# A change to a kernel

A Trainium2 kernel in Tile. Each change is traced through the code before it is run; then its result is given, and at the end why.

## The inputs

From the reference program:

~~~python
D_MODEL = 1024
BATCH = 1
SEQ = 256
DEPTH = 1
MIX_WIDTH = D_MODEL
HEAD_DIM = 64
A_WIDTH = D_MODEL // 4
B_WIDTH = D_MODEL // 2
C_WIDTH = D_MODEL // 4
A_HEADS = A_WIDTH // HEAD_DIM
B_HEADS = B_WIDTH // HEAD_DIM
C_GROUPS = C_WIDTH // HEAD_DIM
IN_COLS = 2 * A_WIDTH + 3 * B_WIDTH + 2 * C_WIDTH
CHUNK = 128
MOBA_BLOCK = 256
MOBA_TOPK = 3
Q_BLK = 64
CONV_WIDTH = 31
MEM_LEN = 256
X_HEADS = 4
X_HEAD_DIM = D_MODEL // X_HEADS
D_FF = 4 * D_MODEL
EPS = 1e-6
DEPTH_2 = 2
N_MIXERS = 3
GRID_W = 64
Q_BLOCK = 128
D_FF_2 = 2816
FFN_RES = 0.5
DIFF_HEAD_DIM = 64
DIFF_HEADS = D_MODEL // (2 * DIFF_HEAD_DIM)
ROPE_THETA = 500000.0
ROPE_DIMS = DIFF_HEAD_DIM // 4
NA_HEAD_DIM = 64
NA_HEADS = D_MODEL // NA_HEAD_DIM
NA_WIN_H = 8
NA_WIN_W = 16
GQA_HEAD_DIM = 64
GQA_Q_HEADS = D_MODEL // GQA_HEAD_DIM
GQA_KV_HEADS = GQA_Q_HEADS // 4
AXIAL_THETA = 10000.0
N_A = len(range(0, DEPTH_2, N_MIXERS))
N_B = len(range(1, DEPTH_2, N_MIXERS))
_drawn_inputs = setup_inputs
def setup_inputs(seed=0):
    out = dict(first_inputs(seed))
    for name, value in second_inputs(seed + 1).items():
        if name != "x":
            out[name + "_2"] = value
    return out
def setup_inputs(seed=0):
    import zlib
    import numpy as np
    out = dict(_drawn_inputs(seed))
    spreads = {}
    factors = {'gate_ln_g': 10.465,
     'gate_ln_b': 21.841,
     'b_s': 16.519,
     'conv_gn_b': 12.221,
     'na_rpb_2': 5.675,
     'b_dw': 3.172,
     'conv_gn_g': 2.922,
     'diff_lambda_2': 2.835}
    for name, (base, spread) in spreads.items():
        noise = np.random.default_rng([zlib.crc32(name.encode()), seed]).standard_normal(out[name].shape)
        drawn = base * np.exp(spread * noise) if base else spread * noise
        out[name] = __import__('jax').numpy.asarray(drawn.astype(out[name].dtype))
    for name, factor in factors.items():
        out[name] = (out[name] * factor).astype(out[name].dtype)
    return out
~~~

## The kernel

This version passes the check below. Parts that the changes do not touch are left out, as marked.

~~~python
import math
from contextlib import ExitStack, contextmanager
import numpy as np
import concourse.bass as bass
import concourse.tile as tile
from concourse import mybir
F32 = mybir.dt.float32
F32R = mybir.dt.float32r
AF = mybir.ActivationFunctionType
ALU = mybir.AluOpType
AX = mybir.AxisListType
SEQ = 256
D = 1024
KT = 8
EPS = 1e-6
BIG = 1e30
LAM_INIT = 0.8 - 0.6 * math.exp(-0.3 * 0)
LATE = 300
SIDE_TAPS = 6
PHASES = ["mix", "cross", "rffn", "s00", "diff", "s01", "s10", "na", "s11"]
GAINS = {
    "mix": (("pre_mix_g", 0), ("post_mix_g", 0), 1.0),
    "cross": (("pre_x_g", 0), ("post_x_g", 0), 1.0),
    "rffn": (("pre_ffn_g", 0), ("post_ffn_g", 0), 1.0),
    "s00": (("norm_g_2", 0, 0), ("norm_g_2", 0, 1), 0.5),
    "diff": (("norm_g_2", 0, 2), ("norm_g_2", 0, 3), 1.0),
    "s01": (("norm_g_2", 0, 4), ("norm_g_2", 0, 5), 0.5),
    "s10": (("norm_g_2", 1, 0), ("norm_g_2", 1, 1), 0.5),
    "na": (("norm_g_2", 1, 2), ("norm_g_2", 1, 3), 1.0),
    "s11": (("norm_g_2", 1, 4), ("norm_g_2", 1, 5), 0.5),
}
GAIN_ROWS = [("mem_g", 0)] + [GAINS[p][j] for p in PHASES for j in (0, 1)]
SWIGLU = {
    "s00": ("ffn1_wg_2", "ffn1_wu_2", "ffn1_wd_2", 0),
    "s01": ("ffn2_wg_2", "ffn2_wu_2", "ffn2_wd_2", 0),
    "s10": ("ffn1_wg_2", "ffn1_wu_2", "ffn1_wd_2", 1),
    "s11": ("ffn2_wg_2", "ffn2_wu_2", "ffn2_wd_2", 1),
}
def rows(name, k, c0=0, n=1024, idx=0):
    return ((name, idx, k, c0, n),)
def cols(name, c0, idx=0):
    return tuple((name, idx, k, c0, 128) for k in range(KT))
class Slots:
    def __init__(self, pool, name, n):
        self.pool, self.name = pool, name
        self.free = [f"{name}{i}" for i in range(n)]
        self.held = {}
        self.low = n
        self.count = 0
    def get(self, shape, dtype=F32):
        tag = self.free.pop(0)
        self.low = min(self.low, len(self.free))
        self.count += 1
        t = self.pool.tile(shape, dtype, name=f"{tag}_{self.count}", tag=tag, bufs=1)
        self.held[id(t)] = (t, tag)
        return t
    def put(self, *ts):
        for t in ts:
            self.free.append(self.held.pop(id(t))[1])
class Kernel:
    def __init__(self, ctx, tc, aps, specs, out, phases):
        self.tc, self.nc, self.aps, self.out = tc, tc.nc, aps, out
        self.specs, self.phases = specs, phases
        nc = self.nc
        con = ctx.enter_context(tc.tile_pool(name="con", bufs=1))
        big = ctx.enter_context(tc.tile_pool(name="big", bufs=1))
        psum = ctx.enter_context(tc.tile_pool(name="psum", bufs=1, space=bass.MemoryType.PSUM))
        self.con = con
        self.stat = ctx.enter_context(tc.tile_pool(name="stat", bufs=12))
        self.RAW = Slots(big, "raw", 4)
        self.WHL = Slots(big, "whl", 11)
        self.L = Slots(big, "big", 6)
        self.S = Slots(big, "sml", 19)
        self.B = Slots(psum, "bank", 8)
        self.x = con.tile([128, 2, D], F32, name="x")
        self.ident = con.tile([128, 128], F32, name="ident")
        self.mhalf = con.tile([128, 16], F32, name="mhalf")
        nc.vector.memset(self.mhalf, -0.5)
        self.klo = [con.tile([128, 2, SEQ], F32R, name=f"klo{i}") for i in range(3)]
        for t in self.klo:
            nc.gpsimd.memset(t[64:128, 0].bitcast(F32), 0.0)
            nc.gpsimd.memset(t[0:64, 1].bitcast(F32), 0.0)
        self.n_klo = 0
        self.n_dma = self.n_split = self.n_use = 0
        self.ready = {}
        self.flip = 0
        self.bg = []
        self.pend = None
        self.half_done = []
    def w_dma(self, most=1 << 30):
        while self.n_dma < min(len(self.specs), most) and self.RAW.free:
            t = self.RAW.get([128, 1024])
            self.nc.sync.dma_start(out=t, in_=self.aps["w"][self.n_dma])
            self.ready[self.n_dma] = t
            self.n_dma += 1
    def w_hi(self, n=1):
        for _ in range(n):
            i = self.n_split
            if i >= self.n_dma or not self.WHL.free:
                return
            raw = self.ready[i]
            t = self.WHL.get([128, 2, 1024], F32R)
            with self.later_by(LATE):
                self.nc.scalar.activation(out=t[:, 0], in_=raw, func=AF.Copy)
            self.half_done.append((i, raw, t))
            self.n_split += 1
    def w_lo(self):
        for i, raw, t in self.half_done:
            with self.later_by(LATE):
                self.nc.vector.tensor_sub(out=t[:, 1], in0=raw, in1=t[:, 0].bitcast(F32))
            self.RAW.put(raw)
            self.ready[i] = t
        self.half_done = []
        self.w_dma()
    @contextmanager
    def later_by(self, n):
        was = self.tc.cur_priority
        self.tc.cur_priority = was + n
        yield
        self.tc.cur_priority = was + 1
    def pump(self, n=1):
        for _ in range(n):
            self.w_hi()
            self.w_lo()
        self.background(3)
    def background(self, n):
        for _ in range(min(n, len(self.bg))):
            self.bg.pop(0)()
    def W(self, spec):
        assert self.specs[self.n_use] == spec, (self.n_use, self.specs[self.n_use], spec)
        self.w_lo()
        self.w_dma()
        while self.n_split <= self.n_use:
            was = self.n_split
            self.w_hi()
            self.w_lo()
            assert self.n_split > was, "no room for a weight piece"
        t = self.ready.pop(self.n_use)
        self.n_use += 1
        return t
    def done(self, p):
        self.WHL.put(p)
        self.pump(2 if len(self.WHL.free) > 2 else 1)
    def st(self, n=1):
        return self.stat.tile([128, 16], F32, name="st", tag="st")[:, :n]
    def mm3(self, out, ah, al, bh, bl, first, last):
        mm = self.nc.tensor.matmul
        mm(out, lhsT=ah, rhs=bh, start=first, stop=False)
        mm(out, lhsT=ah, rhs=bl, start=False, stop=False)
        mm(out, lhsT=al, rhs=bh, start=False, stop=last)
    def hilo(self, hi, lo, src):
        self.nc.scalar.activation(out=hi, in_=src, func=AF.Copy)
        self.nc.vector.tensor_sub(out=lo, in0=src, in1=hi.bitcast(F32))
    def table(self, func):
        self.nc.scalar.activation(out=self.st(), in_=self.mhalf[:, 0:1], func=func)
    def evac(self, out, src):
        self.flip ^= 1
        if self.flip:
            self.nc.scalar.activation(out=out, in_=src, func=AF.Copy)
        else:
            self.nc.vector.tensor_copy(out=out, in_=src)
    def rsqrt(self, out, ms, scale=None):
        n = ms.shape[-1]
        t = self.st(n)
        if scale is None:
            self.nc.gpsimd.tensor_scalar(out=t, in0=ms, scalar1=EPS, scalar2=None, op0=ALU.add)
        else:
            self.nc.gpsimd.tensor_scalar(
                out=t, in0=ms, scalar1=scale, scalar2=EPS, op0=ALU.mult, op1=ALU.add
            )
        self.nc.gpsimd.tensor_tensor(out=out, in0=t, in1=self.mhalf[:, :n], op=ALU.pow)
    def rsqrt2(self, out, a, b):
        t = self.st()
        self.nc.gpsimd.tensor_scalar(
            out=t, in0=a, scalar1=b, scalar2=EPS, op0=ALU.add, op1=ALU.add
        )
        self.nc.gpsimd.tensor_tensor(out=out, in0=t, in1=self.mhalf[:, :1], op=ALU.pow)
    def load_gain(self, row):
        g = []
        for j in range(2):
            t = self.S.get([128, 512])
            self.nc.sync.dma_start(out=t, in_=self.aps["gains"][GAIN_ROWS.index(row), :, 512 * j : 512 * j + 512])
            g.append(t)
        return g
    def gains_for(self, ph):
        i = self.phases.index(ph)
        self.post_g = self.load_gain(GAINS[ph][1])
        self.pre_g = self.load_gain(GAINS[self.phases[i + 1]][0]) if i + 1 < len(self.phases) else None
    def pre_vec(self, half, ss, gain, src=None):
        nc = self.nc
        src = self.x if src is None else src
        r = self.st()
        self.rsqrt2(r, ss[:, 0:1], ss[:, 1:2])
        h = []
        for j in range(2):
# ... lines 196 to 199 left out
            )
            h.append(t)
        return h
    def squares(self, half, src=None):
        src = self.x if src is None else src
        ss = self.st(2)
        junk = self.S.get([128, 512])
        for j in range(2):
            self.nc.scalar.activation(
                out=junk, in_=src[:, half, 512 * j : 512 * j + 512], func=AF.Square,
                scale=1.0 / 32, accum_out=ss[:, j : j + 1],
            )
        self.S.put(junk)
        return ss
    def chain(self, half, acc, factor, dst):
        nc = self.nc
        ss, s2 = self.st(2), self.st(2)
        r = self.st()
        yg = []
        for j in range(2):
            t = self.S.get([128, 512])
            yg.append(t)
            junk = self.S.get([128, 512])
            nc.scalar.activation(
                out=junk, in_=acc[j], func=AF.Square, scale=1.0 / 32, accum_out=ss[:, j : j + 1]
            )
            nc.vector.scalar_tensor_tensor(
# ... lines 227 to 234 left out
        for j in range(2):
            xs = self.x[:, half, 512 * j : 512 * j + 512]
            nc.vector.scalar_tensor_tensor(
                out=xs, in0=yg[j], scalar=r, in1=xs, op0=ALU.mult, op1=ALU.add
            )
            if self.pre_g is None:
                nc.sync.dma_start(
                    out=self.out[128 * half : 128 * half + 128, 512 * j : 512 * j + 512], in_=xs
                )
            else:
                nc.scalar.activation(
                    out=yg[j], in_=xs, func=AF.Square, scale=1.0 / 32, accum_out=s2[:, j : j + 1]
                )
        self.S.put(*yg)
        if half:
            self.S.put(*self.post_g)
        self.w_lo()
        if self.pre_g is None:
            return
        yield
# ... lines 255 to 257 left out
        yield
        if not dst:
            dst.extend(self.new_feat())
        for j in range(2):
# ... lines 262 to 264 left out
    def to_feat(self, half, h, dst):
        for j in range(2):
            self.feat4(half, h[j], dst[j])
        self.S.put(*h)
    def feat4(self, half, src, dst, n=4, k0=0):
        b = self.B.get([128, 512])
        for c in range(n):
            self.nc.tensor.transpose(b[:, 128 * c : 128 * c + 128], src[:, 128 * c : 128 * c + 128], self.ident)
        s = b[:, : 128 * n].rearrange("p (k t) -> p k t", k=n)
        sl = slice(128 * half, 128 * half + 128)
        self.hilo(dst[:, k0 : k0 + n, 0, sl], dst[:, k0 : k0 + n, 1, sl], s)
        self.B.put(b)
    def feat_both(self, src, dst, n, k0):
        b = self.B.get([128, 512])
        for c in range(n):
            for half in range(2):
                o = 256 * c + 128 * half
                self.nc.tensor.transpose(b[:, o : o + 128], src(half)[:, 128 * c : 128 * c + 128], self.ident)
        s = b[:, : 256 * n].rearrange("p (k t) -> p k t", k=n)
        self.hilo(dst[:, k0 : k0 + n, 0], dst[:, k0 : k0 + n, 1], s)
        self.B.put(b)
    def new_feat(self):
        return [self.L.get([128, 4, 2, SEQ], F32R) for _ in range(2)]
    def kt(self, ft, k, half=None):
        t = ft[k // 4]
        sl = slice(0, SEQ) if half is None else slice(128 * half, 128 * half + 128)
        return t[:, k % 4, 0, sl], t[:, k % 4, 1, sl]
    def tok_piece(self, acc, lhs, p, first, last):
        for j in range(2):
            self.tok_half(acc, lhs, p, j, first, last)
    def tok_half(self, acc, lhs, p, j, first, last):
        c = slice(512 * j, 512 * j + 512)
        self.mm3(acc[j], lhs[0], lhs[1], p[:, 0, c], p[:, 1, c], first, last)
    def feat_cols(self, out, p, ft):
        for k in range(KT):
            c = slice(128 * k, 128 * k + 128)
            xh, xl = self.kt(ft, k)
            self.mm3(out, p[:, 0, c], p[:, 1, c], xh, xl, k == 0, k == KT - 1)
    def feat_wide(self, out, p, ft):
        mm = self.nc.tensor.matmul
        for k in range(KT):
            c = slice(128 * k, 128 * k + 128)
            x = ft[k // 4][:, k % 4].rearrange("p a t -> p (a t)")
            if k < KT - 1:
                mm(out, lhsT=p[:, 0, c], rhs=x, start=k == 0, stop=False)
            mm(out[:, :SEQ], lhsT=p[:, 1, c], rhs=x[:, :SEQ], start=False, stop=False)
            if k == KT - 1:
                mm(out, lhsT=p[:, 0, c], rhs=x, start=False, stop=True)
    def add_parts(self, out, b):
        self.nc.scalar.activation(out=out, in_=b[:, SEQ:], func=AF.Copy)
        self.nc.vector.tensor_tensor(out=out, in0=out, in1=b[:, :SEQ], op=ALU.add)
        self.B.put(b)
    def piece_pass(self, acc, x, p, part, first, last):
        for j in range(2):
            c = slice(512 * j, 512 * j + 512)
            self.nc.tensor.matmul(acc[j], lhsT=x, rhs=p[:, part, c], start=first, stop=last)
    def xstage(self, ft, specs, each, mid=None, early=None):
        ps = []
        for half in range(2):
# ... lines 324 to 343 left out
    def step(self):
        if self.pend is not None:
            next(self.pend, None)
# ... lines 347 to 359 left out
        for n, (first, lhs, get, after) in enumerate(lag1):
# ... lines 361 to 374 left out
    def later(self, spec):
        cell = []
        def get():
            if not cell:
                cell.append(self.W(spec))
            return cell[0]
        return get
    def ffn(self, ph, ft):
# ... lines 383 to 395 left out
        plan, LAG = self.ffn_plan(nf, nch, relu)
        hid = {}
        tok = {}
        def hid_of(f):
            if f // 4 not in hid:
                hid[f // 4] = self.L.get([128, 4, 2, SEQ], F32R)
            return hid[f // 4]
        def each(half, b):
            ts = []
            if relu:
# ... lines 406 to 418 left out
        def chunk(half):
            for j, t in enumerate(tok[half]):
                self.feat4(half, t, hid_of(4 * j))
                self.S.put(t)
# ... lines 423 to 469 left out
    def hk(self, hid, f, half):
        t = hid[f // 4]
        sl = slice(128 * half, 128 * half + 128)
        return t[:, f % 4, 0, sl], t[:, f % 4, 1, sl]
    @staticmethod
    def ffn_plan(nf, nch, relu):
        LAG = 7
        step = 2 if relu else 1
        ups = [list(range(f, f + step)) for f in range(nch, nf, step)]
        plan, d = [], 0
# ... lines 480 to 490 left out
        rest = list(range(d, total))
        if rest:
            plan.append(([], rest))
        return plan, LAG
    def values(self, ft, specs, mid=None):
        v = self.L.get([128, 2, D])
        def each(half, acc):
            for j in range(2):
                self.evac(v[:, half, 512 * j : 512 * j + 512], acc[j])
            self.B.put(*acc)
        self.xstage(ft, specs, each, mid)
        return v
    def value_parts(self, ft, specs, mid=None):
        v = [self.L.get([128, 2, D], F32R) for _ in range(2)]
        def each(half, acc):
            for j in range(2):
                c = slice(512 * j, 512 * j + 512)
                self.hilo(v[0][:, half, c], v[1][:, half, c], acc[j])
            self.B.put(*acc)
        self.xstage(ft, specs, each, mid)
        return v
    def scale_rows(self, e, sm, r):
        self.nc.vector.reciprocal(out=r, in_=sm)
        for half in range(2):
            self.nc.vector.tensor_scalar(
                out=e[:, half], in0=e[:, half], scalar1=r[:, half : half + 1], scalar2=None, op0=ALU.mult
            )
    def turn_parts(self, e):
        b = self.B.get([128, 512])
        for kt in range(2):
            for half in range(2):
                c = 256 * kt + 128 * half
                self.nc.tensor.transpose(b[:, c : c + 128], e[:, half, 128 * kt : 128 * kt + 128], self.ident)
        self.S.put(e)
        t = [self.S.get([128, 512], F32R) for _ in range(2)]
        self.hilo(t[0], t[1], b)
        self.B.put(b)
        return t
    def weigh(self, out, v, t, c):
        for kt in range(2):
            q = slice(256 * kt, 256 * kt + 256)
            self.mm3(out, v[0][:, kt, c], v[1][:, kt, c], t[0][:, q], t[1][:, q], kt == 0, kt == 1)
    def qk_parts(self, qsrc, ksrc, scale):
# ... lines 534 to 550 left out
        return q, k, kl
    def qk_product(self, out, parts, x, c):
        q, k, kl = parts
        n = out.shape[-1]
        self.nc.tensor.matmul(out, lhsT=q[:, x, c], rhs=k[:, x, 0:n], start=True, stop=False)
        self.nc.tensor.matmul(out, lhsT=q[:, x, c], rhs=kl[:, x, 0:n], start=False, stop=True)
    def hilo_scaled(self, hi, lo, src, scale):
        self.nc.scalar.activation(out=hi, in_=src, func=AF.Copy, scale=scale)
        self.nc.vector.scalar_tensor_tensor(
            out=lo, in0=src, scalar=scale, in1=hi.bitcast(F32), op0=ALU.mult, op1=ALU.subtract
        )
    def turn(self, e):
        b = self.B.get([128, 512])
        for kt in range(2):
            for half in range(2):
                c = 256 * kt + 128 * half
                self.nc.tensor.transpose(b[:, c : c + 128], e[:, half, 128 * kt : 128 * kt + 128], self.ident)
        self.S.put(e)
        t = self.S.get([128, 512])
        self.evac(t, b)
        self.B.put(b)
        return t
    def out_items(self, name, ot, idx=0):
        items = []
        for k in range(KT):
            get = self.later(rows(name, k, idx=idx))
            after = (lambda k=k: self.L.put(ot[k // 4])) if k % 4 == 3 else None
            items.append((k == 0, lambda half, k=k: self.kt(ot, k, half), get, after))
        return items
    def out_part(self, acc, items):
        for first, lhs, get, _ in items:
            self.tok_piece(acc, lhs(0), get(), first, False)
            self.pump()
    def out_rest(self, acc, items):
        for first, lhs, get, after in items:
            self.tok_piece(acc, lhs(1), get(), first, False)
            self.WHL.put(get())
            if after is not None:
                after()
            self.pump()
    def new_acc(self):
        return [self.B.get([128, 512]) for _ in range(2)]
    def na(self, ft):
        nc = self.nc
        NH = 16
# ... lines 596 to 598 left out
        def load_bias(h):
            if h < NH:
                t = self.S.get([128, 2, SEQ])
                nc.sync.dma_start(out=t, in_=self.aps["na_bias"][h])
                bias[h] = t
        pb = {}
        def proj(j, part):
            if j >= NH // 2:
                return
            if part == 0:
                pb[j] = self.B.get([128, 512])
            p = self.W(cols(w, 1024 * part + 128 * j))
            self.feat_cols(pb[j][:, 256 * part : 256 * part + 256], p, ft)
            if part == 1:
                b = pb.pop(j)
                qk[j] = self.qk_parts(b[:, 0:SEQ], b[:, SEQ:], 0.125)
                self.B.put(b)
            self.done(p)
# ... lines 617 to 655 left out
        items = self.out_items("na_w_out_2", ot)
        acc = None
        def mid():
            load_bias(0)
            proj(0, 0)
            proj(0, 1)
            load_bias(1)
            self.table(AF.Exp)
# ... lines 664 to 684 left out
    def diff(self, ft):
        nc = self.nc
        NH = 8
        w = "diff_w_in_2"
        CT = self.S.get([128, 2, SEQ])
        ST = self.S.get([128, 2, SEQ])
# ... lines 691 to 695 left out
        def proj(h, part):
# ... lines 697 to 716 left out
            self.done(p)
        def parts(h):
            t = qk[h]
            qk[h] = self.qk_parts(t[:, 0:SEQ], t[:, SEQ:], 1.0)
            self.S.put(t)
# ... lines 722 to 780 left out
        def normalise(h):
            b, r, f, t = av.pop(h)
            nc.vector.tensor_tensor(out=f, in0=f, in1=r, op=ALU.mult)
            for half in range(2):
                nc.vector.scalar_tensor_tensor(
                    out=t[:, half], in0=b[:, half, 0:128], scalar=f[:, half : half + 1], in1=sg,
                    op0=ALU.mult, op1=ALU.mult,
                )
            self.B.put(b)
            o[h] = t
        def turn_o(h):
            if ot[h // 4] is None:
                ot[h // 4] = self.L.get([128, 4, 2, SEQ], F32R)
            t = o.pop(h)
            self.feat_both(lambda half: t[:, half], ot[h // 4], 1, h % 4)
            self.S.put(t)
        items = self.out_items("diff_w_out_2", ot)
        acc = None
        def consts():
            for t, n in ((CT, "rope_c"), (ST, "rope_s"), (lv, "lam"), (sg, "subln")):
                nc.sync.dma_start(out=t, in_=self.aps[n])
            nc.vector.tensor_tensor(out=lv[:, 0::2], in0=lv[:, 0::2], in1=lv[:, 1::2], op=ALU.mult)
            nc.vector.tensor_reduce(out=neglam[:, 0:2], in_=lv[:, 0::2], axis=AX.X, op=ALU.add)
            nc.scalar.activation(out=neglam[:, 0:2], in_=neglam[:, 0:2], func=AF.Exp)
            nc.vector.tensor_sub(out=neglam[:, 2:3], in0=neglam[:, 1:2], in1=neglam[:, 0:1])
            nc.vector.tensor_scalar(out=neglam[:, 3:4], in0=neglam[:, 2:3], scalar1=-LAM_INIT, scalar2=None, op0=ALU.add)
            nc.vector.tensor_scalar(out=sg, in0=sg, scalar1=1.0 - LAM_INIT, scalar2=None, op0=ALU.mult)
            self.S.put(lv)
        neglam = self.con.tile([128, 4], F32, name="neglam")
        def mid():
            consts()
            proj(0, 0)
            proj(0, 1)
# ... lines 814 to 853 left out
    def mem_load(self):
        self.mem = self.L.get([128, 2, D])
        self.nc.sync.dma_start(out=self.mem, in_=self.aps["mem"].rearrange("(h p) d -> p h d", p=128))
        self.mem_g = self.load_gain(("mem_g", 0))
# ... lines 858 to 897 left out
    def cross(self, ft):
        nc = self.nc
        NH = 4
# ... lines 901 to 951 left out
        def value_half(h):
            vp[h] = [self.S.get([128, 2, 256], F32R) for _ in range(2)]
            self.hilo(vp[h][0], vp[h][1], v[:, :, 256 * h : 256 * h + 256])
        def apply(h):
            b = self.B.get([128, 2, SEQ])
            t, w = pt.pop(h), vp.pop(h)
            for dt in range(2):
                self.weigh(b[:, dt], w, t, slice(128 * dt, 128 * dt + 128))
            self.S.put(*t, *w)
            if ot[h // 2] is None:
                ot[h // 2] = self.L.get([128, 4, 2, SEQ], F32R)
            k = slice(2 * (h % 2), 2 * (h % 2) + 2)
            self.hilo(ot[h // 2][:, k, 0], ot[h // 2][:, k, 1], b)
            self.B.put(b)
        items = self.out_items("w_xo", ot)
# ... lines 967 to 997 left out
    def mix(self, ft):
        nc = self.nc
        NH = 8
        S = self.S
# ... lines 1002 to 1005 left out
        bst = self.con.tile([128, 4], F32, name="bst")
        dw = self.con.tile([128, 2, 32], F32, name="dw")
        vt, zg, vn = {}, {}, {}
        y = self.L.get([128, 2, D])
        def consts(*pairs):
            for t, n in pairs:
                nc.sync.dma_start(out=t, in_=self.aps[n])
        def each(half, acc):
            z = S.get([128, 512])
            nc.scalar.activation(out=z, in_=acc[0], func=AF.Gelu)
# ... lines 1016 to 1050 left out
        side = S.get([128, 2, SEQ])
        pads = []
        def mid():
            glu(0)
            self.mem_load()
        def early():
            consts((lng, "gate_ln"), (dw, "dw"), (bst, "b_st"), (wst, "w_st"), (tri, "tri"))
        def tap(ct, j):
            src = pads[ct][:, j : j + SEQ]
            if j > SIDE_TAPS:
                nc.vector.scalar_tensor_tensor(
                    out=cv[:, ct], in0=src, scalar=dw[:, ct, j : j + 1], in1=cv[:, ct],
                    op0=ALU.mult, op1=ALU.add,
                )
            else:
                nc.vector.tensor_scalar(
                    out=cv[:, ct], in0=src, scalar1=dw[:, ct, j : j + 1], scalar2=dw[:, ct, 31:32],
                    op0=ALU.mult, op1=ALU.add,
                )
# ... lines 1070 to 1092 left out
        def side_tap(_, j):
            t = S.get([128, 2, SEQ]) if j else side
            for ct in range(2):
                nc.scalar.activation(
                    out=t[:, ct], in_=pads[ct][:, j : j + SEQ], func=AF.Copy, scale=dw[:, ct, j : j + 1]
                )
            if j:
                nc.gpsimd.tensor_tensor(out=side, in0=side, in1=t, op=ALU.add)
                S.put(t)
# ... lines 1102 to 1133 left out
        def load_bias(h):
            if h < NH:
                t = S.get([128, 384])
                nc.sync.dma_start(out=t, in_=self.aps["alibi"][h])
                bias[h] = t
        def proj(j, part):
            if j >= NH // 2:
                return
            if part == 0:
                pb[j] = self.B.get([128, 512])
            p = self.W(cols("w_in", 512 + 512 * part + 128 * j))
            self.feat_cols(pb[j][:, 256 * part : 256 * part + 256], p, ft)
            if part == 1:
                b = pb.pop(j)
                qk[j] = self.qk_parts(b[:, 0:SEQ], b[:, SEQ:], -0.125)
                self.B.put(b)
            self.done(p)
        span = (slice(0, 128), slice(128, 384))
        prod = (slice(0, 128), slice(256, 512))
# ... lines 1153 to 1178 left out
        def turn(h):
            e = e_t.pop(h)
            b = self.B.get([128, 512])
            for c in range(3):
                nc.tensor.transpose(b[:, 128 * c : 128 * c + 128], e[:, 128 * c : 128 * c + 128], self.ident)
            S.put(e)
            t = S.get([128, 384])
            self.evac(t, b[:, 0:384])
            self.B.put(b)
            pt[h] = t
        def apply(h):
            if h % 4 == 0:
                av[h // 4] = self.B.get([128, 512])
            t = pt.pop(h)
            for c, (half, kt) in enumerate(((0, 0), (1, 0), (1, 1))):
                o = 256 * half + 64 * (h % 4)
                nc.tensor.matmul(
                    av[h // 4][:, o : o + 64], lhsT=t[:, 128 * c : 128 * c + 128],
                    rhs=vt[kt][:, 64 * h : 64 * h + 64], start=c < 2, stop=c != 1,
                )
            S.put(t)
        def normalise(g):
            r = self.st(8)
            nc.vector.reciprocal(out=r, in_=sums.pop(g))
            b = av.pop(g)
            for half in range(2):
                nc.vector.tensor_tensor(
                    out=y[:, half, 256 + 256 * g : 512 + 256 * g].rearrange("p (h d) -> p h d", h=4),
                    in0=b[:, 256 * half : 256 * half + 256].rearrange("p (h d) -> p h d", h=4),
                    in1=r[:, 4 * half : 4 * half + 4].unsqueeze(2).to_broadcast([128, 4, 64]),
                    op=ALU.mult,
                )
            self.B.put(b)
        ot = [None, None]
        items = self.out_items("w_out", ot)
# ... lines 1214 to 1260 left out
        ot[1] = self.L.get([128, 4, 2, SEQ], F32R)
        self.feat_both(lambda half: y[:, half, 512:768], ot[1], 2, 0)
        self.out_part(acc[0], items[4:6])
        for half in range(2):
# ... lines 1265 to 1269 left out
    def mem_pieces(j):
        return [
            (("w_xkv", 0, 2 * q, 1024 + 512 * j, 512), ("w_xkv", 0, 2 * q + 1, 1024 + 512 * j, 512))
            for q in range(4)
        ]
    @staticmethod
    def stream(phases):
        s = []
        for ph in phases:
            if ph == "rffn":
                s += [rows("w_ff1", k) for k in range(KT)]
                plan, LAG = Kernel.ffn_plan(32, 8, True)
                for ups, downs in plan:
                    s += [cols("w_ff1", 128 * f) for f in ups]
                    s += [rows("w_ff2", f) for f in downs]
                s += [rows("w_ff2", f) for f in range(32 - LAG, 32)]
            elif ph in SWIGLU:
                wg, wu, wd, i = SWIGLU[ph]
                s += [((wg, i, k, 0, 512), (wu, i, k, 0, 512)) for k in range(KT)]
                plan, LAG = Kernel.ffn_plan(22, 4, False)
                for ups, downs in plan:
                    for f in ups:
                        s += [cols(wg, 128 * f, i), cols(wu, 128 * f, i)]
                    s += [rows(wd, f, idx=i) for f in downs]
                s += [rows(wd, f, idx=i) for f in range(22 - LAG, 22)]
            elif ph in ("na", "diff"):
                w = ph + "_w_in_2"
                s += [rows(w, k, 2048) for k in range(KT)]
                for j in range(8):
                    s += [cols(w, 128 * j), cols(w, 1024 + 128 * j)]
                s += [rows(ph + "_w_out_2", k) for k in range(KT)]
            elif ph == "cross":
                if "mix" not in phases:
                    s += Kernel.mem_pieces(0) + Kernel.mem_pieces(1)
                q = [[cols("w_xq", 256 * h + 128 * d) for d in range(2)] for h in range(4)]
                k = [[cols("w_xkv", 256 * h + 128 * d) for d in range(2)] for h in range(4)]
                s += k[0] + k[1] + q[0] + k[2] + q[1] + k[3] + q[2] + q[3]
                s += [rows("w_xo", k) for k in range(KT)]
            else:
                s += [(("w_in", 0, k, 0, 512), ("w_in", 0, k, 1536, 512)) for k in range(KT)]
                for ct in range(2):
                    s += [cols("w_in", 2048 + 128 * ct), cols("w_in", 2304 + 128 * ct)]
                for j in range(4):
                    s += [cols("w_in", 512 + 128 * j), cols("w_in", 1024 + 128 * j)]
                s += Kernel.mem_pieces(0) + Kernel.mem_pieces(1)
                s += [rows("w_out", k) for k in range(KT)]
        return s
    def run(self):
        nc = self.nc
        def load_x(half):
            for j in range(2):
                c = slice(512 * j, 512 * j + 512)
                nc.sync.dma_start(
                    out=self.x[:, half, c], in_=self.aps["x"][128 * half : 128 * half + 128, c]
                )
        load_x(0)
        nc.sync.dma_start(out=self.ident, in_=self.aps["ident"])
        g = self.load_gain(GAINS[self.phases[0]][0])
        self.w_dma(3)
        load_x(1)
        self.w_dma()
        ft = self.new_feat()
        h0 = self.pre_vec(0, self.squares(0), g)
        self.pump()
        self.to_feat(0, h0, ft)
        def rest():
            h1 = self.pre_vec(1, self.squares(1), g)
            self.S.put(*g)
            yield
            for j in range(2):
                self.feat4(1, h1[j], ft[j])
                self.S.put(h1[j])
                yield
        self.pend = rest()
        self.mt = None
        for ph in self.phases:
            ft = self.ffn(ph, ft) if ph == "rffn" or ph in SWIGLU else getattr(self, ph)(ft)
def arrays_for(inputs, phases):
    a = {k: np.asarray(v) for k, v in inputs.items()}
    specs = Kernel.stream(phases)
    w = np.empty((len(specs), 128, 1024), np.float32)
    for i, blocks in enumerate(specs):
        c = 0
        for name, idx, k, c0, n in blocks:
            w[i, :, c : c + n] = a[name][idx, 128 * k : 128 * k + 128, c0 : c0 + n]
            c += n
    gains = np.empty((len(GAIN_ROWS), 128, D), np.float32)
    for i, (name, *idx) in enumerate(GAIN_ROWS):
        gains[i] = a[name][tuple(idx)][None, :]
    arr = {
        "x": np.ascontiguousarray(a["x"][0]),
        "w": w,
        "gains": gains,
        "ident": np.eye(128, dtype=np.float32),
    }
    rep = lambda t: np.ascontiguousarray(np.broadcast_to(t, (128,) + t.shape))
    if "cross" in phases or "mix" in phases:
        arr["mem"] = np.ascontiguousarray(a["mem"][0])
    if "mix" in phases:
# ... lines 1369 to 1372 left out
        arr["tri"] = np.ascontiguousarray(
            np.broadcast_to(np.triu(np.ones((128, 128), np.float32))[:, None], (128, 4, 128))
        )
        taps = np.concatenate([a["w_dw"][0], a["b_dw"]], axis=0)
        arr["dw"] = np.ascontiguousarray(taps.reshape(32, 2, 128).transpose(2, 1, 0))
        arr["alibi"] = alibi_const()
    if "diff" in phases:
        arr["rope_c"], arr["rope_s"] = rope_const()
        arr["lam"] = rep(a["diff_lambda_2"][0])
        arr["subln"] = rep(a["diff_subln_2"][0])
    if "na" in phases:
        arr["na_bias"] = window_bias(a["na_rpb_2"][0])
    return specs, arr
def alibi_const():
    t = np.arange(128)
    b = np.empty((8, 128, 384), np.float32)
    for h in range(8):
        slope = 2.0 ** -(h + 1)
        for half, sl in ((0, slice(0, 128)), (1, slice(128, 384))):
            keys = np.arange(128 * half + 128)
            dist = (t + 128 * half)[:, None] - keys[None, :]
            b[h, :, sl] = np.where(dist >= 0, slope * dist, BIG)
    return b
def rope_const():
    inv = np.float32(500000.0) ** (-np.arange(0, 16, 2, dtype=np.float32) / np.float32(16))
    ang = np.arange(SEQ, dtype=np.float32)[None, :] * inv.astype(np.float32)[:, None]
    c = np.ones((64, SEQ), np.float64)
    s = np.zeros((64, SEQ), np.float64)
    c[0:8] = c[8:16] = np.cos(ang.astype(np.float64))
    s[8:16] = np.sin(ang.astype(np.float64))
    s[0:8] = -s[8:16]
    out = []
    for t in (c, s):
        t = np.concatenate([t, t], axis=0).astype(np.float32)
        out.append(np.ascontiguousarray(np.stack([t * np.float32(0.125), t], axis=1)))
    return out
def window_bias(rpb):
    kh, kw, gw = 8, 16, 64
    tok = np.arange(SEQ)
    r, c = tok // gw, tok % gw
    start = np.clip(c - kw // 2, 0, gw - kw)
    dr = r[None, :] - r[:, None] + kh - 1
    dc = c[None, :] - c[:, None] + kw - 1
    ok = (c[None, :] >= start[:, None]) & (c[None, :] < start[:, None] + kw)
    t = np.where(ok, rpb[:, dr, np.where(ok, dc, 0)], np.float32(-BIG))
    return np.ascontiguousarray(t.reshape(-1, 2, 128, SEQ).transpose(0, 2, 1, 3))
def build(tc, aps, specs, out, phases):
    with ExitStack() as ctx:
        k = Kernel(ctx, tc, aps, specs, out, phases)
        k.run()
        return k
def kernel(**inputs):
    import concourse.bacc as bacc
    from concourse.bass_utils import run_bass_kernel_spmd
    specs, arr = arrays_for(inputs, PHASES)
    nc = bacc.Bacc("TRN2", target_bir_lowering=False, num_devices=1)
    aps = {
        k: nc.dram_tensor(f"in_{k}", v.shape, mybir.dt.from_np(v.dtype), kind="ExternalInput").ap()
        for k, v in arr.items()
    }
    out = nc.dram_tensor("out_x", (SEQ, D), F32, kind="ExternalOutput").ap()
    with tile.TileContext(nc) as tc:
        build(tc, aps, specs, out, PHASES)
    r = run_bass_kernel_spmd(nc, [{f"in_{k}": v for k, v in arr.items()}], core_ids=[0])
    return r.results[0]["out_x"].reshape(1, SEQ, D)
~~~

## The check

Each version is built for the chip and then run in the instruction-level simulator with its race detector on. The run must end, and the outputs must be finite and agree with the reference within bounds. A version can fail by a data race, a semaphore race, a deadlock, NaN or inf, wrong values, a read of memory that it has not written, or a refusal by the build. The simulator fills memory that was never written with NaN and refuses most reads of bytes that still belong to an earlier tile. Tile gives a tile its slot at its first write; tiles of one tag take their slots in the order in which the code first writes them, while other ready work may be reordered; a deadlock over slots is found when the kernel is built.

## Change 1, to the kernel above

~~~diff
--- before.py
+++ after.py
@@ -40,33 +40,245 @@
     return ((name, idx, k, c0, n),)
 def cols(name, c0, idx=0):
     return tuple((name, idx, k, c0, 128) for k in range(KT))
+class View:
+    def __init__(self, tile, parts, ids, steps):
+        self.tile, self.parts, self.ids, self.steps = tile, parts, ids, steps
+    @property
+    def shape(self):
+        return [self.parts[1] - self.parts[0], *self.ids.shape]
+    def _with(self, parts, ids, name, *a, **k):
+        return View(self.tile, parts, ids, self.steps + ((name, a, k),))
+    def __getitem__(self, idx):
+        idx = idx if isinstance(idx, tuple) else (idx,)
+        lo, hi, _ = idx[0].indices(self.parts[1] - self.parts[0])
+        p = (self.parts[0] + lo, self.parts[0] + hi)
+        return self._with(p, self.ids[idx[1:]], "__getitem__", idx)
+    def rearrange(self, how, **sizes):
+        left, right = (side.split() for side in how.replace("(", " ( ").replace(")", " ) ").split("->"))
+        def groups(side):
+            out, inside = [], None
+            for w in side:
+                if w == "(":
+                    inside = []
+                elif w == ")":
+                    out.append(inside)
+                    inside = None
+                elif inside is not None:
+                    inside.append(w)
+                else:
+                    out.append([w])
+            return out[1:]
+        known = dict(sizes)
+        for g, n in zip(groups(left), self.ids.shape):
+            rest = [w for w in g if w not in known]
+            if rest:
+                known[rest[0]] = n // math.prod(known[w] for w in g if w in known)
+        shape = [math.prod(known[w] for w in g) for g in groups(right)]
+        return self._with(self.parts, self.ids.reshape(shape), "rearrange", how, **sizes)
+    def bitcast(self, dtype):
+        return self._with(self.parts, self.ids, "bitcast", dtype)
+    def unsqueeze(self, axis):
+        return self._with(self.parts, np.expand_dims(self.ids, axis - 1), "unsqueeze", axis)
+    def to_broadcast(self, shape):
+        return self._with(self.parts, np.broadcast_to(self.ids, shape[1:]), "to_broadcast", shape)
+    def real(self):
+        v = self.tile.real()
+        for name, a, k in self.steps:
+            v = getattr(v, name)(*a, **k)
+        return v
+    def cells(self):
+        cols = np.unique(self.ids // 64).tolist()
+        return [(p, c) for p in range(self.parts[0] // 32, (self.parts[1] + 31) // 32) for c in cols]
+class Tile:
+    def __init__(self, make, shape, before=None, psum=False):
+        self.make, self.before, self.psum = make, before, psum
+        self.made = None
+        self.users = []
+        self.last = {}
+        ids = np.arange(math.prod(shape[1:])).reshape(shape[1:])
+        self.view = View(self, (0, shape[0]), ids, ())
+    def real(self):
+        if self.made is None:
+            self.made = self.make()
+        return self.made
+class Step:
+    def __init__(self, n, engine, call, args, kw):
+        self.n, self.engine, self.call, self.args, self.kw = n, engine, call, args, kw
+        self.rank = n
+        self.preds = set()
+        self.succs = []
+        self.start = self.end = None
+class Engine:
+    def __init__(self, plan, name, nc):
+        self.plan, self.name, self.nc = plan, name, nc
+    def __getattr__(self, op):
+        def record(*args, **kw):
+            return self.plan.add(self.name, op, getattr(self.nc, op), args, kw)
+        return record
+class Plan:
+    COST = {"ACT": (165, 0.87), "DVE": (155, 1.04), "POOL": (150, 2.25)}
+    SEEN = {"PE": 60, "ACT": 38, "DVE": 38, "POOL": 90, "SP": 30}
+    OVERLAP = {"ACT": 105, "DVE": 85, "POOL": 0}
+    BYTES_PER_NS = 270.0
+    LANDING = 1750
+    TABLES = {"Exp": 1, "Silu": 2, "Gelu": 3, "Sigmoid": 4}
+    def __init__(self, nc):
+        self.steps = []
+        self.offset = 0
+        for attr, name in (("tensor", "PE"), ("scalar", "ACT"), ("vector", "DVE"), ("gpsimd", "POOL"), ("sync", "SP")):
+            setattr(self, attr, Engine(self, name, getattr(nc, attr)))
+    def add(self, engine, op, call, args, kw):
+        s = Step(len(self.steps), engine, call, args, kw)
+        s.op = op
+        s.rank += self.offset
+        if op in ("matmul", "transpose", "memset", "stream_shuffle"):
+            outs, ins = [args[0]], list(args[1:]) + list(kw.values())
+        else:
+            outs = [kw[k] for k in ("out", "accum_out") if k in kw]
+            ins = list(args) + [v for k, v in kw.items() if k not in ("out", "accum_out")]
+        outs = [v for v in outs if isinstance(v, View)]
+        ins = [v for v in ins if isinstance(v, View)]
+        s.size = max([v.ids.size for v in outs + ins] or [0])
+        s.psum = any(v.tile.psum for v in ins)
+        s.sbuf2 = sum(not v.tile.psum and v.ids.size > 64 for v in ins) > 1
+        s.rows = outs[0].shape[0] if outs else 128
+        for v in outs + ins:
+            t = v.tile
+            while t.before is not None:
+                s.preds.update(t.before.users)
+                t.before = t.before.before
+        for views, write in ((ins, False), (outs, True)):
+            for v in views:
+                for c in v.cells():
+                    w, rs = v.tile.last.get(c, (None, []))
+                    if w is not None:
+                        s.preds.add(w)
+                    if write:
+                        s.preds.update(rs)
+                        v.tile.last[c] = (s, [])
+                    else:
+                        v.tile.last[c] = (w, rs + [s])
+                if not v.tile.users or v.tile.users[-1] is not s:
+                    v.tile.users.append(s)
+        s.preds.discard(s)
+        self.steps.append(s)
+    def cost(self, s):
+        if s.engine == "PE":
+            n = s.args[0].ids.size
+            if s.op == "transpose":
+                return 110
+            x = s.kw["rhs"]
+            wide = x.tile.dtype == F32 or any(k == "bitcast" and a[0] == F32 for k, a, _ in x.steps)
+            return 2 * max(n * 0.833 + 10, 108) if wide else max(n / 2.4 + 13.4, 110)
+        fixed, each = self.COST[s.engine]
+        d = fixed + each * s.size
+        if s.engine == "ACT" and "accum_out" in s.kw:
+            d += 190
+        if s.op in ("tensor_scalar", "tensor_copy") and s.engine == "DVE" and not s.psum:
+            d = 110 + 0.9 * s.size
+        if s.engine == "POOL" and s.kw.get("op") == ALU.pow:
+            d = 450 + 130 * s.size
+        return d
+    def order(self):
+        import heapq
+        for s in self.steps:
+            s.left = len(s.preds)
+            s.ready = 0.0
+            for p in s.preds:
+                p.succs.append(s)
+        free = dict.fromkeys(self.SEEN, 0.0)
+        soon = {e: [] for e in free}
+        now = {e: [] for e in free}
+        queue = 0.0
+        table = None
+        for s in self.steps:
+            if not s.left:
+                heapq.heappush(soon[s.engine], (0.0, s.rank, s.n))
+        done = 0
+        while done < len(self.steps):
+            best = None
+            for e in free:
+                if now[e]:
+                    t = free[e]
+                elif soon[e]:
+                    t = max(free[e], soon[e][0][0])
+                else:
+                    continue
+                if best is None or t < best[0]:
+                    best = (t, e)
+            t, e = best
+            while soon[e] and soon[e][0][0] <= t:
+                _, rank, n = heapq.heappop(soon[e])
+                heapq.heappush(now[e], (rank, n))
+            s = self.steps[heapq.heappop(now[e])[1]]
+            s.start = t
+            if e == "SP":
+                size = s.kw["out"].ids.size * s.rows * 4 if isinstance(s.kw["out"], View) else 1 << 18
+                free[e] = t + 430
+                queue = max(queue, t + 430) + size / self.BYTES_PER_NS
+                s.end = queue + self.LANDING
+            else:
+                d = self.cost(s)
+                if e == "ACT":
+                    f = self.TABLES.get(getattr(s.kw["func"], "name", str(s.kw["func"]).split(".")[-1]))
+                    if f is not None and f != table:
+                        d += 1290
+                        table = f
+                s.end = t + d
+                free[e] = s.end - self.OVERLAP.get(e, 0)
+                if e == "PE":
+                    s.end += 163
+            for q in s.succs:
+                at = free[e] if q.engine == e and e == "PE" else s.end + self.SEEN[q.engine]
+                q.ready = max(q.ready, at)
+                q.left -= 1
+                if not q.left:
+                    heapq.heappush(soon[q.engine], (q.ready, q.rank, q.n))
+            done += 1
+    def issue(self):
+        self.order()
+        real = lambda v: v.real() if isinstance(v, View) else v
+        for s in sorted(self.steps, key=lambda s: (s.start, s.n)):
+            s.call(*[real(v) for v in s.args], **{k: real(v) for k, v in s.kw.items()})
+class Fixed:
+    def __init__(self, pool):
+        self.pool = pool
+    def tile(self, shape, dtype, name):
+        t = Tile(lambda: self.pool.tile(shape, dtype, name=name), shape)
+        t.dtype = dtype
+        return t.view
 class Slots:
     def __init__(self, pool, name, n):
         self.pool, self.name = pool, name
         self.free = [f"{name}{i}" for i in range(n)]
         self.held = {}
+        self.last = {}
         self.low = n
         self.count = 0
     def get(self, shape, dtype=F32):
         tag = self.free.pop(0)
         self.low = min(self.low, len(self.free))
         self.count += 1
-        t = self.pool.tile(shape, dtype, name=f"{tag}_{self.count}", tag=tag, bufs=1)
-        self.held[id(t)] = (t, tag)
-        return t
+        make = lambda n=self.count: self.pool.tile(shape, dtype, name=f"{tag}_{n}", tag=tag, bufs=1)
+        t = Tile(make, shape, self.last.get(tag), self.name == "bank")
+        t.dtype = dtype
+        self.last[tag] = t
+        self.held[id(t.view)] = (t.view, tag)
+        return t.view
     def put(self, *ts):
         for t in ts:
             self.free.append(self.held.pop(id(t))[1])
 class Kernel:
     def __init__(self, ctx, tc, aps, specs, out, phases):
-        self.tc, self.nc, self.aps, self.out = tc, tc.nc, aps, out
+        self.nc, self.aps, self.out = Plan(tc.nc), aps, out
         self.specs, self.phases = specs, phases
         nc = self.nc
         con = ctx.enter_context(tc.tile_pool(name="con", bufs=1))
         big = ctx.enter_context(tc.tile_pool(name="big", bufs=1))
         psum = ctx.enter_context(tc.tile_pool(name="psum", bufs=1, space=bass.MemoryType.PSUM))
-        self.con = con
-        self.stat = ctx.enter_context(tc.tile_pool(name="stat", bufs=12))
+        self.con = Fixed(con)
+        con = self.con
+        self.stat = Slots(big, "st", 28)
         self.RAW = Slots(big, "raw", 4)
         self.WHL = Slots(big, "whl", 11)
         self.L = Slots(big, "big", 6)
@@ -114,10 +326,10 @@
         self.w_dma()
     @contextmanager
     def later_by(self, n):
-        was = self.tc.cur_priority
-        self.tc.cur_priority = was + n
+        was = self.nc.offset
+        self.nc.offset = was + n
         yield
-        self.tc.cur_priority = was + 1
+        self.nc.offset = was
     def pump(self, n=1):
         for _ in range(n):
             self.w_hi()
@@ -142,7 +354,9 @@
         self.WHL.put(p)
         self.pump(2 if len(self.WHL.free) > 2 else 1)
     def st(self, n=1):
-        return self.stat.tile([128, 16], F32, name="st", tag="st")[:, :n]
+        t = self.stat.get([128, 8])
+        self.stat.put(t)
+        return t[:, :n]
     def mm3(self, out, ah, al, bh, bl, first, last):
         mm = self.nc.tensor.matmul
         mm(out, lhsT=ah, rhs=bh, start=first, stop=False)
@@ -1419,7 +1633,10 @@
 def build(tc, aps, specs, out, phases):
     with ExitStack() as ctx:
         k = Kernel(ctx, tc, aps, specs, out, phases)
+        E = mybir.EngineType
         k.run()
+        with tc.manual_schedule(engines={E.PE, E.Activation, E.DVE, E.Pool, E.SP}):
+            k.nc.issue()
         return k
 def kernel(**inputs):
     import concourse.bacc as bacc
~~~

### Trace

1. The diff, hunk by hunk.
 - `View`, `Tile`, `Step`, `Engine` and `Plan` record every call, derive dependencies per cell (32 partitions × 64 elements of one tile), simulate a schedule, and issue the real calls sorted by `s.start`.
 - `Fixed` makes the `con` tiles lazily.
 - `Slots.get` returns a `View`, linked by `before` to the previous tile of its tag.
 - `Kernel.__init__` puts `Plan(tc.nc)` in place of `tc.nc`. The stat pool of 12 buffers becomes 28 tags `st0..st27` in `big`.
 - `later_by` shifts `nc.offset` instead of `tc.cur_priority`.
 - `st` takes `[128, 8]` and puts it back at once.
 - `build` issues inside `tc.manual_schedule` over five engines.

2. Does a view replay to the right access? `t[64:128, 0].bitcast(F32)` on klo gives parts (64,128), ids of shape (256,), and steps `__getitem__` then `bitcast`, which `real()` applies to the real tile. In `r[:, 4*half : 4*half+4].unsqueeze(2).to_broadcast([128,4,64])` the ids go (4) → (4,1) → (4,64). `"p a t -> p (a t)"` gives 2·256 = 512. Each agrees with the recorded steps.

3. Are operands classified correctly? Matmul, transpose and memset take `args[0]` as output. Apart from `stream_shuffle`, which also takes `args[0]`, other calls use `out` and `accum_out`, and every remaining kw value that is a View is an input. `scalar=r`, `scale=dw[...]` and `scalar1=b` are therefore tracked. DRAM APs are not Views, but the program only reads its DRAM inputs, and the printed output stores go to disjoint blocks.

4. Is slot reuse ordered? On first touch, `s.preds.update(t.before.users)` adds every recorded user of earlier tiles of the tag. The first store to the second weight in `whl0` thus waits for all matmuls of the first. `WHL.put(p)` in `done` follows the recorded reads in code order, so the list is complete there. `order()` starts a step only after its predecessors. Cross-engine readiness is `s.end + SEEN`, and PE to PE it is `free[e]`, both later than the predecessor's start, so the sort is topological. No slot cycle follows.

5. Can `st` lose data, since it is put back before use? The queue is FIFO over 28 tags, so `ss` in `chain` is reused 28 calls later. The printed lifetimes are a few calls long: `ss, s2, r` plus one temporary in the rsqrt helpers. `normalise` asks for `st(8)`, which exactly fills the 8 columns, and `mhalf` keeps 16. Users of `st` in the omitted parts of chain, score and conv_norm cannot be checked here.

6. Space: the old pool was 12·64 = 768 bytes and the new one is 28·32 = 896, a growth of 128. The printed sum is 16384 + 90112 + 49152 + 38912 = 194560 for the slots. x, klo, ident, mhalf, dw and two small tiles add 8192 + 6144 + 512 + 64 + 256 + 64 = 15232, and stats add 896, giving 210688. The Trainium skill's SBUF page puts usable space near 208 KiB = 212992 per partition. About 2,100 bytes remain for any unprinted constants.

7. Tags of lazy constants: the three klo tiles came from one list comprehension in a `bufs=1` pool, told apart only by `name`. `Fixed` passes the same `name`, so its lambda changes nothing in that respect. `E` is bound before `k.run()`; `E.PE` and the other members are looked up after it, in the `with` line. No printed line shows what `manual_schedule` requires, so nothing is concluded from it.

8. PSUM order is next. A chain in one column range is kept: each matmul writes the same cells, so `s.preds.add(w)` orders it after the last. What orders two different column ranges of one bank? `cells()` uses `self.ids // 64` for PSUM tiles too. Columns 0..255 are cells 0..3 and columns 256..511 are cells 4..7, so no edge joins them. The `psum` flag is read only by `cost`.

9. Does that matter? The Trainium skill's PSUM page says a `first_mm` matmul clears the written bits of the whole 2 KiB bank over its quadrants, and that a second group opened there makes the first group's next matmul overwrite its partial sum, with no error. Safety therefore needs group A finished before group B's start matmul. Recorded order gives that; the question is whether `order()` keeps it.

10. Run `apply` of `cross` by hand. `b` is one bank, 2·256 fp32 = 2048 bytes. `weigh(b[:, 0], ...)` records A0 = v0·t0 (start), A1 = v0·t1, A2 = v1·t0, then three more for kt 1. `weigh(b[:, 1], ...)` records B0..B5, B0 again with `start=first`. `turn_parts` makes t0 by `activation` on ACT and t1 by `tensor_sub` on DVE, with `in1=hi.bitcast(F32)`, so t1 must follow t0. In the model t1 costs 155 + 1.04·512 ≈ 687 ns, plus 38 + 60 ns of visibility: it becomes ready for PE about 0.7 µs after t0.

11. Suppose PE reaches this place before t1 is ready. At t0's readiness A0 has the lowest ready rank and is picked. A1 is still in wait. A2 has A1 as predecessor through its cells. B0 needs only t0, v0 and its own cells, and its rank is A0 + 6, below later work, so it is picked next even if other matmuls are ready. B0 clears A0's bits, and A1 then overwrites columns 0..255 instead of adding. On a chip, the largest product of kt 0, hi times hi, is lost: finite, wrong numbers.

12. Could some line hide the window? v0 and v1 come from `value_half`; if v0 arrived after t1, A2 would still wait for v1, and B0 could be picked before it. A PE backlog past t1 and v1 would close it. The cross loop is left out, so its distance cannot be counted. The greedy picker fills a stall with later work and returns to A0 as soon as t0 is ready, which favours the window.

13. The same shape recurs. `qk_product` issues q·k (start), then q·kl. In mix `prod` puts two halves at 0:128 and 256:512, so a second half can start if kl lags k; the qk_parts lines are omitted. `proj` in mix and na fills `pb[j]` halves from two pieces whose hi is on ACT and lo on DVE, so piece 1's hi can precede piece 0's lo. Mix `apply` opens c = 1 before c = 2, and `evac` alternates ACT and DVE between heads, so a lower-rank head can arrive between. Many heads offer the chance.

14. These other PSUM users close. `feat_wide` overlaps columns 0..255 in both kinds of matmul, and its k = 0 start precedes them, so one chain holds. `turn`, `feat4` and `feat_both` only transpose, with nothing accumulating. `tok_half` uses one bank per accumulator.

15. Weighing: dependencies through SBUF, slots and the topological issue order hold, so a race, deadlock or stale read is not indicated. The fault met first is the missing bank-wide order between accumulation groups. It depends on the modelled schedule rather than being certain on every one, yet is exposed in mix, cross and na. The forecast is finite outputs outside the bounds, with a pass possible if every PE arrival falls after its low part.

Verdict before the run: it gives wrong values (chance of passing: 40 in 100).

### Result

The version deadlocked.

~~~text
DeadlockException: Deadlock detected!
Tile sml5_42_519 (needed by I-520, InstActivation from kernel.py::242) is waiting for a slot of tag 'sml5' of pool 'big' (bufs=1); all of that tag's slots are held by sml5_6_116.
Tile raw3_20_579 (needed by I-580, InstDMACopy from kernel.py::242) is waiting for a slot of tag 'raw3' of pool 'big' (bufs=1); all of that tag's slots are held by raw3_16_424.
If the tiles on a line above must be live at the same time, raise bufs= for their tag or give some of them another tag.
  line 1651, in kernel: with tile.TileContext(nc) as tc:
~~~

## Trying a fix

The message says that sml5_42, needed by activation I-520, waits while sml5_6 still holds sml5. DMA I-580 likewise wants raw3 for raw3_20, held by raw3_16, likely stuck behind the first wait. Step 4 orders only a tile's first recorded toucher: `s.preds.update(t.before.users)` runs, then `t.before` becomes None. A second write to other cells, as `t[:, 1]` in `side_tap`, gets no edge to the old users. `order()` may start it first; `real()` then makes the tile before an old use is issued, and the manual engine order cannot go past it. Every toucher must therefore keep the old users as predecessors. Raising the slot count would leave that hole. The same slip, an order owed by a whole tile but kept for some cells, stands in `cells()` for accumulation groups of one PSUM bank (steps 8 to 13).

~~~diff
--- before.py
+++ after.py
@@ -88,5 +88,5 @@
         return v
     def cells(self):
-        cols = np.unique(self.ids // 64).tolist()
+        cols = np.unique(self.ids // (512 if self.tile.psum else 64)).tolist()
         return [(p, c) for p in range(self.parts[0] // 32, (self.parts[1] + 31) // 32) for c in cols]
 class Tile:
@@ -95,4 +95,5 @@
         self.made = None
         self.users = []
+        self.prior = set()
         self.last = {}
         ids = np.arange(math.prod(shape[1:])).reshape(shape[1:])
@@ -146,6 +147,7 @@
             t = v.tile
             while t.before is not None:
-                s.preds.update(t.before.users)
+                t.prior.update(t.before.users)
                 t.before = t.before.before
+            s.preds.update(t.prior)
         for views, write in ((ins, False), (outs, True)):
             for v in views:
~~~

Each step that touches a tile now follows all recorded users of the tag's former tile, so no later tile can be made ahead of an old use. A PSUM tile counts as one column cell, so accumulation groups keep their recorded order. All new edges point backwards, so they form no cycle, and no bytes are added. What remains is a use recorded after its tag was touched anew, in left-out lines, or a rule of `manual_schedule` not printed. A pass is more likely than not. Chance of passing: 77 in 100.

The patched version passed the check.

The run confirms that the build ends and the outputs are within bounds; the patched version was not run on a chip. The `t.prior` edges cure the slot fault. The printed lines do not show which call became I-520, so `side_tap` is only an example of such a write. The `cells()` hunk was not tested alone, so the run does not show whether this schedule needs it. It adds more order than the groups need, giving up free order between transposes into separate columns of one bank. `st` still puts its tile back before use, which only the distance of 28 calls covers.

## Why change 1 failed

The deciding rule comes from the check's description and the message: a tile takes its slot at its first write in issued order, and that write waits until the slot's earlier tile is released. Before the change, Tile ordered the calls itself and gave out the slots while it did so. After the change the order comes from `issue()`, which can put a later part of a new tile before a use of the old one.

On a chip the fault has no effect, because the build stops first.

On a chip. The build stops while the instructions are being ordered, so no program exists and nothing reaches a chip.

The trace in hindsight. Step 4 took the first step recorded on a tile to be the first one issued. Its example hid the gap: the second half of a `whl` tile is safe only because `tensor_sub` into `t[:, 1]` also reads `t[:, 0]`. Step 8 noticed that disjoint cells get no edge but applied it to PSUM groups alone. Running one tile written in independent halves through `add` would have shown the hole.

"No slot cycle follows" and step 15's statements on slots and deadlock are false: the order is topological only over an incomplete edge set. Step 15's "The fault met first" and the verdict of wrong values are false too, since the build stops before any value is computed. Step 14 looks at accumulation and misses the same hole: the later transposes of `turn` and `feat4` write new cells of a bank tile with no edge to the tag's earlier users.

The missing edge between accumulation groups in steps 8 to 13 is in the code. Whether this schedule would make it lose a sum is not shown, since the patched version closed both holes in one run.

To carry over. When a hand-written scheduler tracks dependencies per part of a tile, check that every step which could become the new tile's first write, not only the first one recorded, is ordered after all users of the slot's earlier tile.
